# A change to a kernel

A Trainium2 kernel in Tile for eight cores. Each change is traced through the code before it is run; then its result is given, and at the end why.

## The inputs

From the reference program:

~~~python
D_MODEL = 1024
BATCH = 1
SEQ = 512
DEPTH = 1
N_HEADS = 8
HEAD_DIM = 128
GDN_WIDTH = N_HEADS * HEAD_DIM
SC_WIDTH = D_MODEL
CONV_W = 3
CHUNK = 64
D_FF = 4 * D_MODEL
LN_EPS = 1e-5
RMS_EPS = 1e-6
L2_EPS = 1e-6
DEEPNORM_ALPHA = (2 * DEPTH) ** 0.25
DEEPNORM_BETA = (8 * DEPTH) ** -0.25
IN_SPLITS = (3 * GDN_WIDTH,
             GDN_WIDTH,
             2 * N_HEADS,
             2 * N_HEADS,
             SC_WIDTH,
             SC_WIDTH,
             SC_WIDTH,
             D_MODEL,
             D_MODEL)
IN_COLS = sum(IN_SPLITS)
kernel_name = 'hybrid_gdn_shortconv_deepnorm_encoder'
_drawn_inputs = setup_float32
def setup_float32(seed: int = 0) -> dict:
    key = jax.random.key(0)
    ks = jax.random.split(key, 20)
    f32 = jnp.float32
    nrm = lambda k, shape, s: jax.random.normal(k, shape, f32) * s
    x = jax.random.normal(ks[0], (BATCH, SEQ, D_MODEL), f32)
    w_in = nrm(ks[1], (DEPTH, D_MODEL, IN_COLS), D_MODEL ** -0.5)
    conv_qkv = nrm(ks[2], (DEPTH, CONV_W, 3 * GDN_WIDTH), CONV_W ** -0.5)
    a_log = jnp.log(jax.random.uniform(ks[3], (DEPTH, 2, N_HEADS), f32, 1.0, 16.0))
    dt = jnp.exp(jax.random.uniform(ks[4], (DEPTH, 2, N_HEADS), f32,
                                    math_log(1e-3), math_log(1e-1)))
    dt_bias = dt + jnp.log(-jnp.expm1(-dt))
    gdn_norm_w = 1.0 + nrm(ks[5], (DEPTH, HEAD_DIM), 0.02)
    w_o_gdn = nrm(ks[6], (DEPTH, GDN_WIDTH, D_MODEL), GDN_WIDTH ** -0.5)
    conv_sc = nrm(ks[7], (DEPTH, CONV_W, SC_WIDTH), CONV_W ** -0.5)
    w_o_sc = nrm(ks[8], (DEPTH, SC_WIDTH, D_MODEL), SC_WIDTH ** -0.5)
    w_out = nrm(ks[9], (DEPTH, D_MODEL, D_MODEL), DEEPNORM_BETA * D_MODEL ** -0.5)
    ln1_g = 1.0 + nrm(ks[10], (DEPTH, D_MODEL), 0.02)
    ln1_b = nrm(ks[11], (DEPTH, D_MODEL), 0.02)
    w_up = nrm(ks[12], (DEPTH, D_MODEL, D_FF), D_MODEL ** -0.5)
    b_up = nrm(ks[13], (DEPTH, D_FF), 0.02)
    w_down = nrm(ks[14], (DEPTH, D_FF, D_MODEL), DEEPNORM_BETA * D_FF ** -0.5)
    b_down = nrm(ks[15], (DEPTH, D_MODEL), 0.02)
    ln2_g = 1.0 + nrm(ks[16], (DEPTH, D_MODEL), 0.02)
    ln2_b = nrm(ks[17], (DEPTH, D_MODEL), 0.02)
    return {'x': x, 'w_in': w_in, 'conv_qkv': conv_qkv, 'a_log': a_log, 'dt_bias': dt_bias,
            'gdn_norm_w': gdn_norm_w, 'w_o_gdn': w_o_gdn, 'conv_sc': conv_sc, 'w_o_sc': w_o_sc,
            'w_out': w_out, 'ln1_g': ln1_g, 'ln1_b': ln1_b, 'w_up': w_up, 'b_up': b_up,
            'w_down': w_down, 'b_down': b_down, 'ln2_g': ln2_g, 'ln2_b': ln2_b}
def setup_float32(seed=0):
    import zlib
    import numpy as np
    out = dict(_drawn_inputs(seed))
    spreads = {}
    factors = {'gdn_norm_w': 22.599,
     'ln1_g': 2.792,
     'ln1_b': 2.751,
     'b_up': 4.773,
     'b_down': 18.726,
     'ln2_g': 8.122,
     'ln2_b': 8.191}
    for name, (base, spread) in spreads.items():
        noise = np.random.default_rng([zlib.crc32(name.encode()), seed]).standard_normal(out[name].shape)
        drawn = base * np.exp(spread * noise) if base else spread * noise
        out[name] = jnp.asarray(drawn.astype(out[name].dtype))
    for name, factor in factors.items():
        out[name] = (out[name] * factor).astype(out[name].dtype)
    return out
def setup_inputs():
    return {k: jnp.asarray(v).astype(jnp.bfloat16) for k, v in setup_float32(0).items()}
~~~

## The kernel

This version passes the check below. Parts that the changes do not touch are left out, as marked.

~~~python
import contextlib
import numpy as np
import ml_dtypes
import concourse.bass as bass
from concourse import mybir
BF = mybir.dt.bfloat16
F32 = mybir.dt.float32
AF = mybir.ActivationFunctionType
OP = mybir.AluOpType
ALPHA = 2.0 ** 0.25
GROUPS = [list(range(8))]
AXES = ("core_a", "core_b", "hbm")
LEVELS = (2, 4, 8, 16, 32, 64)
def input_shard_spec():
    return {
        "w_up": (None, None, AXES),
        "b_up": (None, AXES),
        "w_down": (None, AXES, None),
    }
def _const_table():
    idx = np.arange(128)
    eye = np.eye(128)
# ... lines 23 to 32 left out
    for d in range(2):
        for s in LEVELS:
            low = (idx // s) % 2 == 0
            f = low if d == 0 else ~low
            near = (idx[:, None] // (2 * s)) == (idx[None, :] // (2 * s))
            m = eye - (near & ~f[:, None] & f[None, :])
            cols.append(m[:, f])
    cols.append(((idx[:, None] - idx[None, :]) % 16 == 0) / 1024.0)
    cols.append((idx[:, None] == idx[None, :] // 16) * 1.0)
    return np.concatenate(cols, axis=1).astype(ml_dtypes.bfloat16)
def kernel(tc, ins, outs):
    nc = tc.nc
    V, S, G, PE = nc.vector, nc.scalar, nc.gpsimd, nc.tensor
# ... lines 46 to 49 left out
    with contextlib.ExitStack() as st:
        sb = st.enter_context(tc.sbuf_pool(name="sb", bufs=1))
        ps = st.enter_context(tc.psum_pool(name="ps", bufs=1))
        def T(shape, dt=BF, name=None, tag=None, bufs=1):
            if tag is None:
                return sb.tile(shape, dt, name=name)
            return sb.tile(shape, dt, name=name, tag=tag, bufs=bufs)
        cnt = [0]
        def P(tag, dt=F32, bufs=2):
            cnt[0] += 1
            shape = [128, 512] if dt == F32 else [128, 1024]
            return ps.tile(shape, dt, tag=tag, bufs=bufs, name="%s_%d" % (tag, cnt[0]))
        oA = T([128, 8, 64], name="oA")
# ... lines 63 to 71 left out
        semof = {id(t): s for t, s in zip(dests, cc.sems)}
        def send(dst, src, dst_ap=None, **kw):
            sem = semof[id(dst)]
            inc = cc.remote_dma_broadcast_einops(dst[:] if dst_ap is None else dst_ap, src, remote_sem=sem, **kw)
            cc.wait_inc(sem, inc, acquire=[dst[:]])
        st.enter_context(tc.manual_schedule())
        wm = T([128, 512], name="wm")
        V.memset(wm[:], 0.0)
        epsln = T([128, 1], F32, name="epsln")
        V.memset(epsln[:], 1e-5)
        warm = T([128, 4], F32, name="warm")
        S.activation(warm[:, 0:1], epsln[:], AF.Softplus)
        vpid = nc.vector.partition_id()
        def spin(p, n, cols=512):
            for _ in range(n):
                PE.matmul(p[:, 0:cols], lhsT=wm[:, 0:128], rhs=wm[:, 0:cols], start=True, stop=True)
# ... lines 88 to 91 left out
        G.affine_select(out=ident[:], in_=ident[:], compare_op=OP.not_equal, fill=1.0, base=0,
                        pattern=[[-1, 128]], channel_multiplier=1)
# ... lines 94 to 96 left out
        for d in range(2):
            t = T([128, 128], name="tri%d" % d)
            sgn = 1 if d == 0 else -1
            G.affine_select(out=t[:], in_=ones32[:], compare_op=OP.is_ge, fill=0.0, base=0,
                            pattern=[[sgn, 128]], channel_multiplier=-sgn)
            tri.append(t)
        rows = T([64, 128], name="rows")
        G.memset(rows[:], 0.0)
        rms1 = T([128, 128], name="rms1")
        G.memset(rms1[:], 1.0 / 128)
        mean1 = T([128, 128], name="mean1")
        G.memset(mean1[:], 1.0 / 1024)
        onec = T([128, 1], name="onec")
        G.memset(onec[:], 1.0)
        epsq = T([128, 1], F32, name="epsq")
        G.memset(epsq[:], 128e-6 * 4e-6)
        ecst = T([128, 16], F32, name="ecst")
        G.memset(ecst[:], float(np.e))
        halfc = T([128, 4], F32, name="halfc")
        G.memset(halfc[:], 0.5)
        xrt = T([128, 4, 1024], name="xrt", tag="xr")
        xr = [xrt[:, i] for i in range(4)]
        for i in range(4):
            nc.sync.dma_start(out=xr[i], in_=x[i * 128:(i + 1) * 128, :])
        wab = T([128, 8, 32], name="wab")
        nc.sync.dma_start(out=wab[:], in_=w_in[:, 4096:4128].rearrange("(k p) c -> p k c", p=128))
        pid = nc.sync.partition_id()
        rowt = T([64, 1024], name="rowt")
        adt = T([128, 2, 16], name="adt")
        S.dma_start(out=adt[:, 0, :], in_=ins["a_log"][0:1].rearrange("o d h -> o (d h)").to_broadcast([128, 16]))
        S.dma_start(out=adt[:, 1, :], in_=ins["dt_bias"][0:1].rearrange("o d h -> o (d h)").to_broadcast([128, 16]))
        S.dma_start(out=rowt[0:9, :], in_=ins["conv_qkv"][0].rearrange("t (g c) -> (t g) c", g=3))
        S.dma_start(out=rowt[32:35, :], in_=ins["conv_sc"][0])
        rowb = T([32, 128], name="rowb")
        def load_w(name, col, width=128, n=1):
            t = T([128, 8, width], name=name, tag="w%d" % width, bufs=7 if width == 128 else 1)
            src = w_in[:, bass.ds(pid * width + col, width)].rearrange("(k p) c -> p k c", p=128)
            for h in range(n):
                ks = slice(h * 8 // n, (h + 1) * 8 // n)
                nc.sync.dma_start(out=t[:, ks, :], in_=src[:, ks, :])
            return t
        wk = load_w("wk", 1024, n=2)
        ctab = T([128, 1664], name="ctab")
# ... lines 140 to 154 left out
        nc.sync.dma_start(out=rq[:, 1, :], in_=ins["b_down"][0].rearrange("(q c) -> q c", q=8))
        def load_big(name, src, n, tag=None):
            t = T([128, 8, 1024], name=name, tag=tag)
            v = src.rearrange("(k p) c -> p k c", p=128)
            step = 8 // n
            for i in range(n):
                nc.sync.dma_start(out=t[:, i * step:(i + 1) * step, :], in_=v[:, i * step:(i + 1) * step, :])
            return t
        wosc = load_big("wosc", ins["w_o_sc"][0], 2, tag="wb")
        wog = load_big("wog", ins["w_o_gdn"][0], 2)
# ... lines 165 to 170 left out
        for j, nm in enumerate(("ln2_g", "ln2_b")):
            nc.sync.dma_start(out=ln2[:, j, :], in_=ins[nm][0].rearrange("(q c) -> q c", q=8).unsqueeze(1).to_broadcast([8, 16, 128]))
        big = [ctab[:, d * 128:(d + 1) * 128] for d in range(2)]
        nident = ctab[:, 256:384]
        m1 = [ctab[:, 384 + d * 128:384 + (d + 1) * 128] for d in range(2)]
        lvm = [[ctab[:, 640 + (d * 6 + l) * 64:640 + (d * 6 + l + 1) * 64] for l in range(6)] for d in range(2)]
        def bc(ap, n):
            return ap.unsqueeze(1).to_broadcast([128, n, ap.shape[-1]])
        def bl(ap, n):
            return ap.unsqueeze(2).to_broadcast([128, ap.shape[-1], n])
        def c4(ap):
            return ap.rearrange("p (c t) -> p c t", c=4)
        def mm(o, l, r, a=True, z=True, **kw):
            PE.matmul(o, lhsT=l, rhs=r, start=a, stop=z, **kw)
        def ck(c):
            return slice(c * 128, (c + 1) * 128)
        eA16 = T([128, 16], F32, name="eA16")
        G.tensor_tensor(eA16[:], ecst[:], adt[:, 0, :], op=OP.pow)
        xT = T([128, 8, 512], name="xT")
        for i in range(4):
            for h, (tag, eng) in enumerate((("z", V.tensor_copy), ("u", S.copy))):
                p = P(tag, BF)
                for k in range(4):
                    PE.transpose(p[:, ck(k)], xr[i][:, ck(h * 4 + k)], ident[:])
                eng(xT[:, h * 4:h * 4 + 4, ck(i)], p[:, 0:512].rearrange("p (k t) -> p k t", k=4))
        pab = P("g")
        for c in range(4):
            for k in range(8):
                mm(pab[:, c * 32:(c + 1) * 32], xT[:, k, ck(c)], wab[:, k, :], k == 0, k == 7)
        adsel = T([128, 4], F32, name="adsel")
        V.tensor_copy(adsel[:, 2:4].unsqueeze(2), adt[:, 1, :].rearrange("p (d h) -> p d h", d=2)[:, :, bass.ds(vpid, 1)])
        V.tensor_copy(adsel[:, 0:2].unsqueeze(2), eA16[:].rearrange("p (d h) -> p d h", d=2)[:, :, bass.ds(vpid, 1)])
        V.tensor_copy(rows[0:9, :].unsqueeze(1), rowt[0:9, :].rearrange("p (h c) -> p h c", h=8)[:, bass.ds(vpid, 1), :])
        V.tensor_copy(rows[32:35, :].unsqueeze(1), rowt[32:35, :].rearrange("p (h c) -> p h c", h=8)[:, bass.ds(vpid, 1), :])
        abv = pab[:, 0:128].rearrange("p (c y h) -> p y c h", c=4, y=4)
        absel = T([128, 4, 4], F32, name="absel")
        V.tensor_copy(absel[:].unsqueeze(3), abv[:, :, :, bass.ds(vpid, 1)])
        sm = T([128, 4, 8], F32, name="sm")
        av, sp, g8, binv = (sm[:, i, :] for i in range(4))
        V.tensor_tensor(av.rearrange("p (d c) -> p d c", d=2), absel[:, 0:2, :], bl(adsel[:, 2:4], 4), op=OP.add)
        eb = T([128, 8], F32, name="eb")
        V.tensor_scalar(eb[:].rearrange("p (d c) -> p d c", d=2), absel[:, 2:4, :], -1.0, 80.0, op0=OP.mult, op1=OP.min)
        S.activation(sp, av, AF.Softplus)
        S.activation(eb[:], eb[:], AF.Exp)
        ghi = T([128, 8], name="ghi")
        glo = T([128, 8], name="glo")
        V.scalar_tensor_tensor(g8.rearrange("p (d c) -> p d c", d=2), sp.rearrange("p (d c) -> p d c", d=2), -1.0,
                               bl(adsel[:, 0:2], 4), op0=OP.mult, op1=OP.mult)
        V.tensor_copy(ghi[:], g8)
        V.tensor_tensor(glo[:], g8, ghi[:], op=OP.subtract)
        prow = P("g", BF)
        PE.transpose(prow[:, 0:64], rows[:], ident[0:64, 0:64])
        cw = T([128, 64], F32, name="cw")
        V.tensor_copy(cw[:], prow[:, 0:64])
        def taps(cols, name, eng=G):
            t = T([128, 3, 128], name=name)
            for j, c in enumerate(cols):
                eng.tensor_scalar(t[:, j, :], ident[:], cw[:, c:c + 1], None, op0=OP.mult)
            return t
        tk = taps((1, 4, 7), "tk", V)
        tq = taps((0, 3, 6), "tq")
        def proj(p, w, ks, off=0):
            for k in ks:
                mm(p[:], w[:, k, off:off + 128], xT[:, k, :], k == 0, k == 7)
        def conv(y, t, src):
            mm(y[:], t[:, 1, :], src[:], True, False)
            mm(y[:, 1:512], t[:, 0, :], src[:, 0:511], False, False)
            mm(y[:, 0:511], t[:, 2, :], src[:, 1:512], False, True)
        def silu2(y, r):
            th = T([128, 512], F32, name=r.name + "t", tag="ct", bufs=2)
            S.activation(th[:], y[:], AF.Tanh, scale=0.5)
            V.scalar_tensor_tensor(r[:], th[:], 1.0, y[:], op0=OP.add, op1=OP.mult)
        env = {}
        kT, qT, vT = (T([128, 512], name=n) for n in ("kT", "qT", "vT"))
        jobs, pending = [], []
        def flush():
            while pending:
                pending.pop(0)()
        def bg(n=1):
            for _ in range(n):
                if not jobs:
                    return
                dep, fn = jobs.pop(0)
                if dep:
                    flush()
                e = fn()
                if e:
                    pending.append(e)
        def add(fn, dep=False):
            jobs.append((dep, fn))
        def add_proj(w, evac, off=0):
            box = {}
            def step(j):
                if j == 0:
                    box["p"] = P("pj")
                proj(box["p"], w, (2 * j, 2 * j + 1), off)
                return (lambda: evac(box["p"])) if j == 3 else None
            return [lambda j=j: step(j) for j in range(4)]
        def raw(name):
            def evac(p):
                env[name] = T([128, 512], name=name, tag="cs", bufs=2)
                S.copy(env[name][:], p[:])
            return evac
        def j_conv(tf, name, r):
            def run():
                y = P("g")
                conv(y, tf(), env[name])
                return lambda: silu2(y, r)
            return run
        def j_tok(srcT, name, scale=None):
            def run():
                p = P("g", BF)
                for c in range(4):
                    PE.transpose(p[:, ck(c)], srcT[:, ck(c)], ident[:])
                def evac():
                    t = env[name] = T([128, 4, 128], name=name)
                    if scale is None:
                        S.copy(t[:], c4(p[:, 0:512]))
                    else:
                        V.tensor_tensor(t[:], c4(p[:, 0:512]), bl(scale(), 128), op=OP.mult)
                return evac
            return run
        def j_keys():
            run = j_tok(kT, "ktok")()
            def evac():
                run()
                srt = env["srt"] = T([128, 4], F32, name="srt")
                G.tensor_tensor(srt[:], ssp[:], halfc[:], op=OP.pow)
                G.tensor_tensor(srt[:], srt[:], halfc[:], op=OP.mult)
                for nm, row in (("ke", 0), ("kd", 1)):
                    env[nm] = []
                    for d in range(2):
                        t = T([128, 4, 128], name="%s%d" % (nm, d))
                        lo = (1 if nm == "ke" else 0) if d == 0 else (0 if nm == "ke" else 1)
                        G.tensor_tensor(t[:, lo:lo + 3], env["ktok"][:, lo:lo + 3], bl(egx[:, row, d * 4 + lo:d * 4 + lo + 3], 128), op=OP.mult)
                        env[nm].append(t)
                dg, dgl = env["dg"], env["dgl"] = [], []
                for d in range(2):
                    t = T([128, 2, 128], name="dgl%d" % d)
                    for i in range(2):
                        G.tensor_scalar(t[:, i, :], ident[:], egx[:, 2, d * 4 + 1 + i:d * 4 + 2 + i], None, op0=OP.mult)
                    dgl.append(t)
                for d in range(2):
                    t = T([128, 4, 128], name="dg%d" % d)
                    lo = 1 - d
                    G.tensor_tensor(t[:, lo:lo + 3], bc(ident[:], 3), bl(egx[:, 0, d * 4 + lo:d * 4 + lo + 3], 128), op=OP.mult)
                    dg.append(t)
            return evac
        def j_att():
            pa = P("g")
            for c in range(4):
                mm(pa[:, ck(c)], kT[:, ck(c)], qT[:, ck(c)])
            def evac():
                env["AT"] = []
                for d in range(2):
                    t = T([128, 4, 128], name="AT%d" % d)
                    V.tensor_tensor(t[:], c4(pa[:]), dti[d][:], op=OP.mult)
                    env["AT"].append(t)
                q2 = env["q2"] = T([128, 512], name="q2")
                S.activation(q2[:], qT[:], AF.Square, scale=0.128)
            return evac
        def e_z(pz):
            zt = T([128, 512], F32, name="zt", tag="ct", bufs=2)
            S.activation(zt[:], pz[:], AF.Tanh, scale=0.5)
            zz = T([128, 512], F32, name="zz", tag="ct", bufs=2)
            S.activation(zz[:], pz[:], AF.Copy, scale=env["nwh"][:])
            zg = env["zg"] = T([128, 512], name="zg")
            V.scalar_tensor_tensor(zg[:], zt[:], 1.0, zz[:], op0=OP.add, op1=OP.mult)
        def e_scc(p):
            env["scc"] = T([128, 512], name="scc")
            S.copy(env["scc"][:], p[:])
        def e_scx(p):
            env["prod"] = T([128, 512], name="prod")
            V.tensor_tensor(env["prod"][:], p[:], env["scc"][:], op=OP.mult)
        def j_csc():
            y = P("g")
            conv(y, tsc, env["prod"])
            def evac():
                env["scy"] = T([128, 512], F32, name="scy", tag="ct", bufs=2)
                S.copy(env["scy"][:], y[:])
            return evac
        def e_scb(p):
            scT = T([128, 512], name="scT")
            V.tensor_tensor(scT[:], p[:], env["scy"][:], op=OP.mult)
            send(scA, scT[:], rearrange="R p (g S a) -> S p R (g a)", sizes={"g": 4, "a": 16})
        def e_gate(b):
            def evac(p):
                if b == 0:
                    env["gs"], env["gt"] = T([128, 2, 512], name="gs"), T([128, 2, 512], name="gt")
                gs, gt = env["gs"], env["gt"]
                S.activation(gt[:, b, :], p[:], AF.Tanh, scale=0.5)
                V.tensor_scalar(gs[:, b, :], gt[:, b, :], 0.5, 0.5, op0=OP.mult, op1=OP.add)
                if b:
                    send(gA, gs[:].rearrange("p b t -> p (b t)"), dst_ap=gA[:].rearrange("p r b t -> p r (b t)"),
                         rearrange="R p (g S a) -> S p R (g a)", sizes={"g": 8, "a": 16})
                    S.activation(warm[:, 1:2], gs[:, 1, 0:1], AF.Abs_reciprocal_sqrt, bias=epsln[:])
            return evac
        def f_small():
            prow = P("g", BF)
            PE.transpose(prow[:, 0:21], rowb[0:21, :], ident[0:21, 0:21])
            cb = T([128, 21], F32, name="cb")
            V.tensor_copy(cb[:], prow[:, 0:21])
            nwh = T([128, 1], F32, name="nwh")
            V.tensor_scalar(nwh[:], cb[:, 20:21], 0.5, None, op0=OP.mult)
            b1c = T([128, 8], name="b1c")
            V.tensor_copy(b1c[:], cb[:, 8:16])
            xmy = T([128, 8, 64], name="xmy")
            V.tensor_copy(xmy[:].rearrange("p k (g a) -> p (k g) a", g=4).unsqueeze(2),
                          xT[:].rearrange("p k (g s a) -> p (k g) s a", g=4, a=16)[:, :, bass.ds(vpid, 1), :])
            env.update(cb=cb, nwh=nwh, b1c=b1c, xmy=xmy)
            yield
        def j_small():
            for _ in f_small():
                pass
        Q, VV, Z = add_proj(wq, raw("qs")), add_proj(wv, raw("vs_")), add_proj(wz, e_z)
        CC, CX, CB = add_proj(wscc, e_scc), add_proj(wscx, e_scx), add_proj(wscb, e_scb)
        G0, G1 = add_proj(wg, e_gate(0)), add_proj(wg, e_gate(1), 128)
        D = True
        for fn, dep in ((Q[0], 0), (Q[1], 0), (Q[2], 0), (Q[3], 0), (VV[0], 0), (VV[1], 0), (VV[2], 0), (VV[3], 0),
                        (j_conv(lambda: tq, "qs", qT), D), (j_small, 0), (Z[0], 0), (Z[1], 0), (j_conv(lambda: tv, "vs_", vT), D), (j_keys, 0), (Z[2], 0),
                        (Z[3], 0), (j_att, D), (j_tok(qT, "qtok"), 0), (G0[0], D), (G0[1], 0),
                        (j_tok(vT, "vs", lambda: env["srt"][:]), 0), (G0[2], 0), (G0[3], 0), (G1[0], D), (G1[1], 0), (G1[2], 0),
                        (G1[3], 0), (CC[0], D), (CC[1], 0), (CC[2], 0), (CC[3], 0), (CX[0], D), (CX[1], 0), (CX[2], 0),
                        (CX[3], 0), (CB[0], D), (CB[1], 0), (j_csc, D), (CB[2], 0), (CB[3], 0)):
            add(fn, bool(dep))
        kp = P("pj")
        proj(kp, wk, range(8))
        ks = T([128, 512], name="ks", tag="cs", bufs=2)
        S.copy(ks[:], kp[:])
        zf = [[T([128, 4, 128], name="zf%d_%d" % (d, l), tag="zf%d" % (d * 6 + l)) for l in range(6)] for d in range(2)]
        def zinit(ls, eng):
            for l in ls:
                for d in range(2):
                    eng.tensor_copy(zf[d][l][:], bc(ident[:], 4))
# ... lines 405 to 412 left out
        ngc = T([128, 8], F32, name="ngc")
        V.tensor_scalar(ngc[:], pgc[:, 0:8], -1.0, None, op0=OP.mult)
        V.tensor_copy(gex[:, 0, :], pgc[:, 0:8])
        V.tensor_copy(gex[:, 2, :], pgc[:, 8:16])
        V.tensor_tensor(gex[:, 1, :], gex[:, 2, :], gex[:, 0, :], op=OP.subtract)
        V.tensor_scalar(binv, eb[:], 1.0, None, op0=OP.add)
        egx = T([128, 3, 8], F32, name="egx")
        S.activation(egx[:], gex[:], AF.Exp)
        dti = []
        tv = taps((2, 5, 8), "tv", V)
        zinit((2, 3), V)
        def decay_mm(d):
            p = P("z")
            for c in range(4):
                n = d * 4 + c
                mm(p[:, ck(c)], ghi[:, n:n + 1].to_broadcast([128, 128]), tri[d][:], True, False)
                mm(p[:, ck(c)], glo[:, n:n + 1].to_broadcast([128, 128]), tri[d][:], False, False)
                mm(p[:, ck(c)], ident[:], big[d], False, True)
            return p
        def decay_exp(d, p, cs):
            if not cs[0]:
                dti.append(T([128, 4, 128], name="dti%d" % d))
            for c in cs:
                S.activation(dti[d][:, c, :], p[:, ck(c)], AF.Exp, bias=ngc[:, d * 4 + c:d * 4 + c + 1])
        pd0 = decay_mm(0)
        yk = P("g")
        conv(yk, tk, ks)
        pd1 = decay_mm(1)
        silu2(yk, kT)
# ... lines 442 to 444 left out
        decay_exp(1, pd1, (0, 1, 2, 3))
        bg(2)
        pg = P("g")
        for c in range(4):
# ... lines 449 to 456 left out
            Tm.append(T([128, 4, 128], name="Tm%d" % d, tag="Tm%d" % d))
            U.append(T([128, 4, 128], name="U%d" % d))
        ssp = T([128, 4], F32, name="ssp")
        V.tensor_scalar(ssp[:], pss[:, 0:4], 4e-6, None, op0=OP.add)
        ai = T([128, 8], F32, name="ai")
        V.tensor_tensor(ai[:].rearrange("p (d c) -> p d c", d=2), binv.rearrange("p (d c) -> p d c", d=2),
                        bc(ssp[:], 2), op=OP.mult)
        aa = T([128, 8], F32, name="aa")
        V.reciprocal(aa[:], ai[:])
        bg(2)
        def nmat(d):
            for c in range(4):
                V.scalar_tensor_tensor(N[d][:, c, :], pg[:, ck(c)], aa[:, d * 4 + c:d * 4 + c + 1], dti[d][:, c, :],
                                       op0=OP.mult, op1=OP.mult)
            V.tensor_tensor(nm_[d][:], N[d][:], bc(m1[d], 4), op=OP.mult)
            G.affine_select(out=N[d][:], in_=N[d][:], compare_op=OP.not_equal, fill=1.0, base=0,
                            pattern=[[0, 4], [-1, 128]], channel_multiplier=1)
            p = P("u")
            mm(c4(p[:]), ident[:], bc(ident[:], 4), True, False)
            for c in range(4):
                mm(p[:, ck(c)], nm_[d][:, c, :], ident[:], False, c == 3)
            S.copy(Tm[d][:], c4(p[:]))
        nmat(0)
        bg(2)
        nmat(1)
        for d in range(2):
            V.tensor_tensor(U[d][:], nm_[d][:], bc(ident[:], 4), op=OP.add)
        zinit((4, 5), G)
        tsc = taps((32, 33, 34), "tsc")
        flush()
        def half(ap, s, hf):
            return ap.rearrange("p c (q two s) -> p c q two s", two=2, s=s)[:, :, :, hf, :]
        def half1(ap, s, hf):
            return ap.rearrange("p (q two s) -> p q two s", two=2, s=s)[:, :, hf, :]
        FH = [(0, 1), (1, 0)]
        for l, s in enumerate(LEVELS):
            pz, pu = [], []
            for d in range(2):
                F, H = FH[d]
                p = P("z")
                for c in range(4):
                    mm(p[:, c * 64:(c + 1) * 64], N[d][:, c, :], half1(Tm[d][:, c, :], s, F))
                pz.append(p)
            for d in range(2):
                F, H = FH[d]
                V.tensor_tensor(half(zf[d][l][:], s, F), pz[d][:, 0:256].rearrange("p (c q s) -> p c q s", c=4, s=s),
                                bc(lvm[d][l], 4).rearrange("p c (q s) -> p c q s", s=s), op=OP.mult)
            bg(2)
            for d in range(2):
                F, H = FH[d]
                z = zf[d][l]
                p = P("u")
                if s < 64:
                    for c in range(4):
                        mm(p[:, 256 + c * 64:256 + (c + 1) * 64], U[d][:, c, :], half1(z[:, c, :], s, F))
                for c in range(4):
                    mm(p[:, c * 64:(c + 1) * 64], z[:, c, :], half1(U[d][:, c, :], s, H))
                pu.append(p)
            for d in range(2):
                F, H = FH[d]
                if s < 64:
                    (S.copy if d == 0 else V.tensor_copy)(half(Tm[d][:], s, F), pu[d][:, 256:512].rearrange("p (c q s) -> p c q s", c=4, s=s))
            for d in range(2):
                F, H = FH[d]
                S.copy(half(U[d][:], s, H), pu[d][:, 0:256].rearrange("p (c q s) -> p c q s", c=4, s=s))
            bg(2)
            flush()
        na = T([128, 8], F32, name="na")
        V.tensor_scalar(na[:], aa[:], -1.0, None, op0=OP.mult)
        while "vs" not in env:
            bg(1)
            flush()
        ke, kd, dg, dgl, AT, qtok, vs, q2 = (env[n] for n in ("ke", "kd", "dg", "dgl", "AT", "qtok", "vs", "q2"))
        un, wn, pw, pn = [], [], [], []
        LO = [1, 0]
        for d in range(2):
            p = P("z")
            for c in range(4):
                mm(p[:, ck(c)], U[d][:, c, :], vs[:, c, :])
            pn.append(p)
            p = P("g")
            for c in range(LO[d], LO[d] + 3):
                mm(p[:, ck(c)], U[d][:, c, :], ke[d][:, c, :])
            pw.append(p)
            un.append(T([128, 4, 128], name="un%d" % d, tag="Tm%d" % d))
            wn.append(T([128, 4, 128], name="wn%d" % d, tag="N%d" % d))
        V.tensor_tensor(un[0][:], c4(pn[0][:]), bl(aa[:, 0:4], 128), op=OP.mult)
        for c in range(3):
            S.activation(wn[1][:, c, :], pw[1][:, ck(c)], AF.Copy, scale=na[:, 4 + c:5 + c])
        V.tensor_tensor(wn[0][:, 1:4], c4(pw[0][:])[:, 1:4], bl(na[:, 1:4], 128), op=OP.mult)
        V.tensor_tensor(un[1][:], c4(pn[1][:]), bl(aa[:, 4:8], 128), op=OP.mult)
        bg(1)
        order = [[0, 1, 2, 3], [3, 2, 1, 0]]
        SS = [{}, {}]
        MT = []
        def state(d, i):
            c = order[d][i]
            p = P("z")
            mm(p[:, 0:128], kd[d][:, c, :], un[d][:, c, :], True, i == 0)
            if i:
                mm(p[:, 0:128], MT[d][:, c - 1, :], SS[d][c][:], False, True)
            s_ = T([128, 128], name="S%d_%d" % (d, i))
            (S.copy if d == 0 else V.tensor_copy)(s_[:], p[:, 0:128])
            SS[d][order[d][i + 1]] = s_
        def trans(d):
            p = P("u")
            for c in (1, 2):
                mm(p[:, ck(c)], ident[:], dgl[d][:, c - 1, :], True, False)
                mm(p[:, ck(c)], wn[d][:, c, :], kd[d][:, c, :], False, True)
            m = T([128, 2, 128], name="MT%d" % d)
            (V.tensor_copy if d == 0 else S.copy)(m[:], c4(p[:])[:, 1:3])
            MT.append(m)
        PT = []
        def reads(d):
            p = P("g")
            lo = LO[d]
            for c in range(lo, lo + 3):
                mm(p[:, ck(c)], qtok[:, c, :], dg[d][:, c, :], True, False)
                mm(p[:, ck(c)], wn[d][:, c, :], AT[d][:, c, :], False, True)
            t = T([128, 512], name="PT%d" % d)
            S.copy(t[:, lo * 128:lo * 128 + 384], p[:, lo * 128:lo * 128 + 384])
            PT.append(t)
        state(0, 0)
        trans(0)
        state(1, 0)
        trans(1)
        reads(0)
        state(0, 1)
        reads(1)
        state(1, 1)
        po = [P("u"), P("u")]
        for h in range(2):
            mm(po[h][:, 0:256], wm[:, 0:128], wm[:, 0:256])
        for c in range(4):
            for d in range(2):
                mm(po[c // 2][:, ck(c % 2)], un[d][:, c, :], AT[d][:, c, :], False, False, skip_group_check=True)
        state(0, 2)
        state(1, 2)
        bg(1)
        for c, d in ((1, 0), (2, 1), (1, 1), (2, 0), (0, 1), (3, 0)):
            mm(po[c // 2][:, ck(c % 2)], SS[d][c][:], PT[d][:, ck(c)], False, False, skip_group_check=True)
        zg = env["zg"]
        cb, b1c, xmy = env["cb"], env["b1c"], env["xmy"]
        o2 = T([128, 512], name="o2", tag="zf0")
        rs = T([128, 512], name="rs", tag="zf1")
        og = T([128, 512], name="og", tag="zf2")
        oT = T([128, 512], name="oT", tag="zf3")
        hs = [slice(0, 256), slice(256, 512)]
        prs = [P("z"), P("z")]
        for h in range(2):
            mm(prs[h][:, 0:256], rms1[:], q2[:, hs[h]], True, False)
        for h in range(2):
            S.activation(o2[:, hs[h]], po[h][:, 0:256], AF.Square)
            V.tensor_tensor(og[:, hs[1 - h]], po[1 - h][:, 0:256], zg[:, hs[1 - h]], op=OP.mult)
        for h in range(2):
            mm(prs[h][:, 0:256], rms1[:], o2[:, hs[h]], False, True)
            S.activation(rs[:, hs[h]], prs[h][:, 0:256], AF.Abs_reciprocal_sqrt, bias=epsq[:])
            V.tensor_tensor(oT[:, hs[h]], og[:, hs[h]], rs[:, hs[h]], op=OP.mult)
        send(oA, oT[:], rearrange="R p (g S a) -> S p R (g a)", sizes={"g": 4, "a": 16})
        while jobs:
            bg(1)
        flush()
        xpad = T([128, 4, 8, 2, 16], name="xpad", tag="w128", bufs=7)
        G.memset(xpad[:], 0.0)
        rowq = T([8, 128], F32, name="rowq")
        V.scalar_tensor_tensor(rowq[:], rq[:, 0, :], ALPHA, rq[:, 1, :], op0=OP.mult, op1=OP.add)
        sel8 = T([8, 128], F32, name="sel8")
        V.tensor_copy(sel8[:], ctab[0:8, 1536:1664])
        avg8 = T([128, 128], F32, name="avg8")
        V.tensor_copy(avg8[:], ctab[:, 1408:1536])
        dga = T([128, 8, 128], name="dga", tag="w128", bufs=7)
        for k in range(8):
            G.tensor_scalar(dga[:, k, :], ident[:], cb[:, k:k + 1], ALPHA, op0=OP.mult, op1=OP.mult)
        gAv = gA[:].rearrange("p r b f -> p (r b f)")
        def yhalf(w, act, h, tag):
            p = P(tag)
            for f in range(4):
                ff = h * 4 + f
                for k in range(8):
                    PE.matmul(p[:, f * 64:(f + 1) * 64], lhsT=w[:, k, ff * 128:(ff + 1) * 128], rhs=act[:, k, :], start=k == 0, stop=k == 7)
            return p
        ybg = T([128, 512], name="ybg")
        pbu = P("u")
# ... lines 640 to 642 left out
        bup = T([128, 4], F32, name="bup")
        V.tensor_tensor(bup[:], pbu[:, 0:4], cb[:, 16:20], op=OP.add)
        for k in range(8):
            if k % 2:
                V.tensor_scalar(wup[:, k, :], wup[:, k, :], cb[:, k:k + 1], None, op0=OP.mult)
            else:
                S.activation(wup[:, k, :], wup[:, k, :], AF.Copy, scale=cb[:, k:k + 1])
        for h in range(2):
# ... lines 651 to 654 left out
        for h in range(2):
            sl = slice(h * 256, (h + 1) * 256)
            p = yhalf(wog, oA, h, "pj")
            V.tensor_tensor(mixf[:, sl], p[:, 0:256], gAv[:, sl], op=OP.mult)
            V.tensor_tensor(mix[:, sl], mixf[:, sl], ybg[:, sl], op=OP.add)
        px1 = [P("g"), P("g")]
        for h in range(2):
# ... lines 662 to 713 left out
        def up(g):
            hTs[g] = hT = T([128, 4, 128], name="hT%d" % g, tag="w128", bufs=7)
            hr = T([128, 4, 128], name="hr%d" % g, tag="w128", bufs=7)
            for e in range(2):
                p = P("pj")
                for f in (2 * e, 2 * e + 1):
                    for k in range(8):
                        mm(p[:, (f % 2) * 128:(f % 2 + 1) * 128].rearrange("p (r t) -> p r t", r=8),
                           wup[:, k, f * 128:(f + 1) * 128], x1A[g][:, :, k, :], k == 0, k == 7)
                for f in (2 * e, 2 * e + 1):
                    S.activation(hr[:, f, :], p[:, (f % 2) * 128:(f % 2 + 1) * 128], AF.Relu, bias=bup[:, f:f + 1])
                V.tensor_tensor(hT[:, 2 * e:2 * e + 2, :], hr[:, 2 * e:2 * e + 2, :], hr[:, 2 * e:2 * e + 2, :], op=OP.mult)
        def down(g, c):
            if c == 0:
                pts[g] = T([128, 1024], name="part%d" % g, tag="xrp", bufs=2)
            p = P("g")
            for f in range(4):
                mm(p[:], hTs[g][:, f, :], wdn[:, f, c * 512:(c + 1) * 512], f == 0, f == 3)
            (S.copy if c == 0 else V.tensor_copy)(pts[g][:, c * 512:(c + 1) * 512], p[:])
            if c:
                send(rcv[g], pts[g][:], rearrange="R (S a) (q c) -> S (q a) R c", sizes={"a": 16, "q": 8})
        def last_a(g):
            px = xs[g][:, 0:128]
            for r in range(8):
                mm(px, ident[:], rcv[g][:, r, :], False, r == 7)
            s1 = T([128, 2], F32, name="s1_%d" % g)
            V.tensor_reduce(s1[:, 0:1], px, axis=mybir.AxisListType.X, op=OP.add)
            s2 = T([128, 1], F32, name="s2_%d" % g)
            sq = T([128, 128], F32, name="sq%d" % g, tag="sq", bufs=2)
            S.activation(sq[:], px, AF.Square, accum_out=s2[:])
            sts[g] = [s1, s2]
        def last_b(g):
            s1, s2 = sts[g]
            pm = xs[g][:, 256:258]
            mm(pm[:, 0:1], avg8[:], s1[:, 0:1])
            mm(pm[:, 1:2], avg8[:], s2[:])
            m_ = T([128, 2], F32, name="mean_%d" % g)
            V.tensor_copy(m_[:], pm)
            v_ = T([128, 1], F32, name="var_%d" % g)
            V.scalar_tensor_tensor(v_[:], m_[:, 0:1], m_[:, 0:1], m_[:, 1:2], op0=OP.mult, op1=OP.subtract)
            r_ = T([128, 1], F32, name="rstd_%d" % g)
            S.activation(r_[:], v_[:], AF.Abs_reciprocal_sqrt, scale=-1.0, bias=epsln[:])
            sts[g] += [m_, r_]
        def last_c(g):
            _, _, m_, r_ = sts[g]
            x2c = T([128, 128], F32, name="x2c_%d" % g, tag="x2c", bufs=2)
            V.scalar_tensor_tensor(x2c[:], xs[g][:, 0:128], m_[:, 0:1], ln2[:, 0, :], op0=OP.subtract, op1=OP.mult)
            fin = T([128, 128], name="fin%d" % g)
            V.scalar_tensor_tensor(fin[:], x2c[:], r_[:], ln2[:, 1, :], op0=OP.mult, op1=OP.add)
            send(outb[g], fin[:], repeat="R (q a) c -> S (R a) (q c)", sizes={"q": 8, "a": 16})
            nc.sync.dma_start(out=out[g * 128:(g + 1) * 128, :], in_=outb[g][:])
# ... lines 765 to 789 left out
~~~

## The check

Each version is built for the chip and then run in the instruction-level simulator with its race detector on. The run must end, and the outputs must be finite and agree with the reference within bounds. A version can fail by a data race, a semaphore race, a deadlock, NaN or inf, wrong values, a read of memory that it has not written, or a refusal by the build. The simulator fills memory that was never written with NaN and refuses most reads of bytes that still belong to an earlier tile. Tile gives a tile its slot at its first write; tiles of one tag take their slots in the order in which the code first writes them, while other ready work may be reordered; a deadlock over slots is found when the kernel is built. The race detector takes semaphore waits and drains, with what follows from them, as order. Queue order serves between TensorE's matmuls and transposes, except in the row-tile case below; on another engine it does not order a compute instruction's write after an earlier compute instruction's read, whatever the distance. It also counts as data races, when nothing orders them, two engines on one PSUM bank and 32-partition quadrant, reads included; two matmuls from different row tiles of one tiling mode into one bank and quadrant; and two Pool instructions in which different Q7 cores both read or both write the same 16 partitions, the cores being counted from each operand's start partition. A wait on an engine's compute instruction covers its earlier compute instructions. Most reads of SBUF or PSUM bytes last written under another tensor's name are refused, padding included.

## Change 1, to the kernel above

~~~diff
--- before.py
+++ after.py
@@ -110,7 +110,7 @@
         G.memset(onec[:], 1.0)
         epsq = T([128, 1], F32, name="epsq")
         G.memset(epsq[:], 128e-6 * 4e-6)
-        ecst = T([128, 16], F32, name="ecst")
+        ecst = T([128, 2], F32, name="ecst")
         G.memset(ecst[:], float(np.e))
         halfc = T([128, 4], F32, name="halfc")
         G.memset(halfc[:], 0.5)
@@ -184,8 +184,6 @@
             PE.matmul(o, lhsT=l, rhs=r, start=a, stop=z, **kw)
         def ck(c):
             return slice(c * 128, (c + 1) * 128)
-        eA16 = T([128, 16], F32, name="eA16")
-        G.tensor_tensor(eA16[:], ecst[:], adt[:, 0, :], op=OP.pow)
         xT = T([128, 8, 512], name="xT")
         for i in range(4):
             for h, (tag, eng) in enumerate((("z", V.tensor_copy), ("u", S.copy))):
@@ -197,9 +195,12 @@
         for c in range(4):
             for k in range(8):
                 mm(pab[:, c * 32:(c + 1) * 32], xT[:, k, ck(c)], wab[:, k, :], k == 0, k == 7)
-        adsel = T([128, 4], F32, name="adsel")
-        V.tensor_copy(adsel[:, 2:4].unsqueeze(2), adt[:, 1, :].rearrange("p (d h) -> p d h", d=2)[:, :, bass.ds(vpid, 1)])
-        V.tensor_copy(adsel[:, 0:2].unsqueeze(2), eA16[:].rearrange("p (d h) -> p d h", d=2)[:, :, bass.ds(vpid, 1)])
+        adsel = T([128, 2], F32, name="adsel")
+        V.tensor_copy(adsel[:].unsqueeze(2), adt[:, 1, :].rearrange("p (d h) -> p d h", d=2)[:, :, bass.ds(vpid, 1)])
+        alsel = T([128, 2], F32, name="alsel")
+        V.tensor_copy(alsel[:].unsqueeze(2), adt[:, 0, :].rearrange("p (d h) -> p d h", d=2)[:, :, bass.ds(vpid, 1)])
+        aexp = T([128, 2], F32, name="aexp")
+        G.tensor_tensor(aexp[:], ecst[:], alsel[:], op=OP.pow)
         V.tensor_copy(rows[0:9, :].unsqueeze(1), rowt[0:9, :].rearrange("p (h c) -> p h c", h=8)[:, bass.ds(vpid, 1), :])
         V.tensor_copy(rows[32:35, :].unsqueeze(1), rowt[32:35, :].rearrange("p (h c) -> p h c", h=8)[:, bass.ds(vpid, 1), :])
         abv = pab[:, 0:128].rearrange("p (c y h) -> p y c h", c=4, y=4)
@@ -207,7 +208,7 @@
         V.tensor_copy(absel[:].unsqueeze(3), abv[:, :, :, bass.ds(vpid, 1)])
         sm = T([128, 4, 8], F32, name="sm")
         av, sp, g8, binv = (sm[:, i, :] for i in range(4))
-        V.tensor_tensor(av.rearrange("p (d c) -> p d c", d=2), absel[:, 0:2, :], bl(adsel[:, 2:4], 4), op=OP.add)
+        V.tensor_tensor(av.rearrange("p (d c) -> p d c", d=2), absel[:, 0:2, :], bl(adsel[:], 4), op=OP.add)
         eb = T([128, 8], F32, name="eb")
         V.tensor_scalar(eb[:].rearrange("p (d c) -> p d c", d=2), absel[:, 2:4, :], -1.0, 80.0, op0=OP.mult, op1=OP.min)
         S.activation(sp, av, AF.Softplus)
@@ -215,7 +216,7 @@
         ghi = T([128, 8], name="ghi")
         glo = T([128, 8], name="glo")
         V.scalar_tensor_tensor(g8.rearrange("p (d c) -> p d c", d=2), sp.rearrange("p (d c) -> p d c", d=2), -1.0,
-                               bl(adsel[:, 0:2], 4), op0=OP.mult, op1=OP.mult)
+                               bl(aexp[:], 4), op0=OP.mult, op1=OP.mult)
         V.tensor_copy(ghi[:], g8)
         V.tensor_tensor(glo[:], g8, ghi[:], op=OP.subtract)
         prow = P("g", BF)
@@ -322,9 +323,11 @@
                 mm(pa[:, ck(c)], kT[:, ck(c)], qT[:, ck(c)])
             def evac():
                 env["AT"] = []
+                att = T([128, 4, 128], name="att")
+                S.copy(att[:], c4(pa[:]))
                 for d in range(2):
                     t = T([128, 4, 128], name="AT%d" % d)
-                    V.tensor_tensor(t[:], c4(pa[:]), dti[d][:], op=OP.mult)
+                    G.tensor_tensor(t[:], att[:], dti[d][:], op=OP.mult)
                     env["AT"].append(t)
                 q2 = env["q2"] = T([128, 512], name="q2")
                 S.activation(q2[:], qT[:], AF.Square, scale=0.128)
@@ -335,20 +338,24 @@
             zz = T([128, 512], F32, name="zz", tag="ct", bufs=2)
             S.activation(zz[:], pz[:], AF.Copy, scale=env["nwh"][:])
             zg = env["zg"] = T([128, 512], name="zg")
-            V.scalar_tensor_tensor(zg[:], zt[:], 1.0, zz[:], op0=OP.add, op1=OP.mult)
+            G.tensor_scalar(zt[:], zt[:], 1.0, None, op0=OP.add)
+            G.tensor_tensor(zg[:], zt[:], zz[:], op=OP.mult)
         def e_scc(p):
             env["scc"] = T([128, 512], name="scc")
             S.copy(env["scc"][:], p[:])
         def e_scx(p):
             env["prod"] = T([128, 512], name="prod")
             V.tensor_tensor(env["prod"][:], p[:], env["scc"][:], op=OP.mult)
-        def j_csc():
-            y = P("g")
-            conv(y, tsc, env["prod"])
-            def evac():
-                env["scy"] = T([128, 512], F32, name="scy", tag="ct", bufs=2)
-                S.copy(env["scy"][:], y[:])
-            return evac
+            sc_conv()
+        def sc_conv():
+            prod = env["prod"]
+            scy, yl, yr = (T([128, 512], F32, name=n) for n in ("scy", "scyl", "scyr"))
+            G.tensor_scalar(scy[:], prod[:], cw[:, 33:34], None, op0=OP.mult)
+            G.tensor_scalar(yl[:, 1:512], prod[:, 0:511], cw[:, 32:33], None, op0=OP.mult)
+            G.tensor_scalar(yr[:, 0:511], prod[:, 1:512], cw[:, 34:35], None, op0=OP.mult)
+            G.tensor_tensor(scy[:, 1:512], scy[:, 1:512], yl[:, 1:512], op=OP.add)
+            G.tensor_tensor(scy[:, 0:511], scy[:, 0:511], yr[:, 0:511], op=OP.add)
+            env["scy"] = scy
         def e_scb(p):
             scT = T([128, 512], name="scT")
             V.tensor_tensor(scT[:], p[:], env["scy"][:], op=OP.mult)
@@ -363,7 +370,6 @@
                 if b:
                     send(gA, gs[:].rearrange("p b t -> p (b t)"), dst_ap=gA[:].rearrange("p r b t -> p r (b t)"),
                          rearrange="R p (g S a) -> S p R (g a)", sizes={"g": 8, "a": 16})
-                    S.activation(warm[:, 1:2], gs[:, 1, 0:1], AF.Abs_reciprocal_sqrt, bias=epsln[:])
             return evac
         def f_small():
             prow = P("g", BF)
@@ -386,13 +392,10 @@
         CC, CX, CB = add_proj(wscc, e_scc), add_proj(wscx, e_scx), add_proj(wscb, e_scb)
         G0, G1 = add_proj(wg, e_gate(0)), add_proj(wg, e_gate(1), 128)
         D = True
-        for fn, dep in ((Q[0], 0), (Q[1], 0), (Q[2], 0), (Q[3], 0), (VV[0], 0), (VV[1], 0), (VV[2], 0), (VV[3], 0),
-                        (j_conv(lambda: tq, "qs", qT), D), (j_small, 0), (Z[0], 0), (Z[1], 0), (j_conv(lambda: tv, "vs_", vT), D), (j_keys, 0), (Z[2], 0),
-                        (Z[3], 0), (j_att, D), (j_tok(qT, "qtok"), 0), (G0[0], D), (G0[1], 0),
-                        (j_tok(vT, "vs", lambda: env["srt"][:]), 0), (G0[2], 0), (G0[3], 0), (G1[0], D), (G1[1], 0), (G1[2], 0),
-                        (G1[3], 0), (CC[0], D), (CC[1], 0), (CC[2], 0), (CC[3], 0), (CX[0], D), (CX[1], 0), (CX[2], 0),
-                        (CX[3], 0), (CB[0], D), (CB[1], 0), (j_csc, D), (CB[2], 0), (CB[3], 0)):
-            add(fn, bool(dep))
+        vtok = j_tok(vT, "vs", lambda: env["srt"][:])
+        for fn in (*Q, *VV, j_conv(lambda: tq, "qs", qT), j_keys, j_small, Z[0], Z[1], Z[2], Z[3], j_conv(lambda: tv, "vs_", vT), G0[0],
+                   j_att, G0[1], G0[2], G0[3], j_tok(qT, "qtok"), vtok, G1[0], G1[1], G1[2], G1[3], *CC, *CX, *CB):
+            add(fn)
         kp = P("pj")
         proj(kp, wk, range(8))
         ks = T([128, 512], name="ks", tag="cs", bufs=2)
@@ -463,7 +466,7 @@
                         bc(ssp[:], 2), op=OP.mult)
         aa = T([128, 8], F32, name="aa")
         V.reciprocal(aa[:], ai[:])
-        bg(2)
+        flush()
         def nmat(d):
             for c in range(4):
                 V.scalar_tensor_tensor(N[d][:, c, :], pg[:, ck(c)], aa[:, d * 4 + c:d * 4 + c + 1], dti[d][:, c, :],
@@ -473,6 +476,7 @@
                             pattern=[[0, 4], [-1, 128]], channel_multiplier=1)
             p = P("u")
             mm(c4(p[:]), ident[:], bc(ident[:], 4), True, False)
+            bg(2 if d == 0 else 0)
             for c in range(4):
                 mm(p[:, ck(c)], nm_[d][:, c, :], ident[:], False, c == 3)
             S.copy(Tm[d][:], c4(p[:]))
@@ -482,13 +486,12 @@
         for d in range(2):
             V.tensor_tensor(U[d][:], nm_[d][:], bc(ident[:], 4), op=OP.add)
         zinit((4, 5), G)
-        tsc = taps((32, 33, 34), "tsc")
-        flush()
         def half(ap, s, hf):
             return ap.rearrange("p c (q two s) -> p c q two s", two=2, s=s)[:, :, :, hf, :]
         def half1(ap, s, hf):
             return ap.rearrange("p (q two s) -> p q two s", two=2, s=s)[:, :, hf, :]
         FH = [(0, 1), (1, 0)]
+        FILL = ((2, 3), (2, 2), (2, 3), (2, 2), (2, 2), (2, 2))
         for l, s in enumerate(LEVELS):
             pz, pu = [], []
             for d in range(2):
@@ -501,7 +504,8 @@
                 F, H = FH[d]
                 V.tensor_tensor(half(zf[d][l][:], s, F), pz[d][:, 0:256].rearrange("p (c q s) -> p c q s", c=4, s=s),
                                 bc(lvm[d][l], 4).rearrange("p c (q s) -> p c q s", s=s), op=OP.mult)
-            bg(2)
+            flush()
+            bg(FILL[l][0])
             for d in range(2):
                 F, H = FH[d]
                 z = zf[d][l]
@@ -519,13 +523,10 @@
             for d in range(2):
                 F, H = FH[d]
                 S.copy(half(U[d][:], s, H), pu[d][:, 0:256].rearrange("p (c q s) -> p c q s", c=4, s=s))
-            bg(2)
-            flush()
+            bg(FILL[l][1])
         na = T([128, 8], F32, name="na")
         V.tensor_scalar(na[:], aa[:], -1.0, None, op0=OP.mult)
-        while "vs" not in env:
-            bg(1)
-            flush()
+        S.activation(warm[:, 1:2], env["gs"][:, 1, 0:1], AF.Abs_reciprocal_sqrt, bias=epsln[:])
         ke, kd, dg, dgl, AT, qtok, vs, q2 = (env[n] for n in ("ke", "kd", "dg", "dgl", "AT", "qtok", "vs", "q2"))
         un, wn, pw, pn = [], [], [], []
         LO = [1, 0]
@@ -545,7 +546,7 @@
             S.activation(wn[1][:, c, :], pw[1][:, ck(c)], AF.Copy, scale=na[:, 4 + c:5 + c])
         V.tensor_tensor(wn[0][:, 1:4], c4(pw[0][:])[:, 1:4], bl(na[:, 1:4], 128), op=OP.mult)
         V.tensor_tensor(un[1][:], c4(pn[1][:]), bl(aa[:, 4:8], 128), op=OP.mult)
-        bg(1)
+        bg(2)
         order = [[0, 1, 2, 3], [3, 2, 1, 0]]
         SS = [{}, {}]
         MT = []
@@ -578,8 +579,10 @@
             PT.append(t)
         state(0, 0)
         trans(0)
+        bg(1)
         state(1, 0)
         trans(1)
+        flush()
         reads(0)
         state(0, 1)
         reads(1)
@@ -592,7 +595,7 @@
                 mm(po[c // 2][:, ck(c % 2)], un[d][:, c, :], AT[d][:, c, :], False, False, skip_group_check=True)
         state(0, 2)
         state(1, 2)
-        bg(1)
+        bg(2)
         for c, d in ((1, 0), (2, 1), (1, 1), (2, 0), (0, 1), (3, 0)):
             mm(po[c // 2][:, ck(c % 2)], SS[d][c][:], PT[d][:, ck(c)], False, False, skip_group_check=True)
         zg = env["zg"]
~~~

### Trace

1. The diff in order, without judgement.
   - `ecst` shrinks to [128, 2]; `eA16` goes; `adsel` becomes [128, 2]; `alsel` and `aexp` are new.
   - The two consumers change to `bl(adsel[:], 4)` and `bl(aexp[:], 4)`.
   - `j_att` evacuates PSUM through a new `att` on ScalarE and multiplies on Pool.
   - `e_z` moves its gate to Pool in two instructions.
   - `j_csc` (tag "g" PSUM, tag "ct" `scy`) is replaced by `sc_conv` on Pool with three new F32 tiles; `tsc` is dropped.
   - The table-warming activation moves after the level loop.
   - The job list loses every `dep` flag and is reordered: `j_keys` now stands directly before `j_small`.
   - `bg`/`flush` calls move: `flush()` after `aa`, `bg(2)` inside `nmat(0)`, `flush()` plus `FILL` counts per level, later `bg(2)`, `bg(1)`, `flush()`, `bg(2)`.

2. Does the selection before the power change values? `alsel` takes columns (d, vpid) of `adt[:, 0, :]`, cast to F32, and `aexp` is e to that power, [128, 2] in d order. `bl(..., 4)` gives [128, 2, 4], as `g8` viewed "p (d c)" needs. `adsel[:]` now holds the old columns 2:4. Writers precede readers, under the same names. Closed by `G.tensor_tensor(aexp[:], ecst[:], alsel[:], op=OP.pow)`.

3. Are the new Pool operands legal? `att` is SBUF, written by `S.copy(att[:], c4(pa[:]))`, so Pool sees no PSUM. `zt` and `zz` are SBUF F32, and `zt` is changed in place at identical addresses. `prod` is SBUF bf16; `cw[:, 33:34]` is an F32 [P, 1] scalar. All start at partition 0, so each Q7 core keeps its own 16 partitions; the Trainium skill's GPSIMD page gives core k partitions 16k to 16k+15.

4. Is `sc_conv` the same convolution? The old taps were columns 32, 33, 34, with tap 0 on `src[:, 0:511]` into `y[:, 1:512]`. The new code writes `yl[:, 1:512]` from `prod[:, 0:511]` with column 32, and `yr[:, 0:511]` from `prod[:, 1:512]` with column 34. The adds read exactly columns 1:512 and 0:511, so `yl` column 0 and `yr` column 511, never written, are never read. Values agree.

5. Job indices in the new list: Q 0-3, VV 4-7, conv q 8, `j_keys` 9, `j_small` 10, Z 11-14, conv v 15, G0[0] 16, `j_att` 17, G0[1..3] 18-20, qtok 21, vtok 22, G1 23-26, CC 27-30, CX 31-34, CB 35-38. The printed `bg` calls before level 0 are 2 + 2 + 2 = 6. Lines 405 to 412, 442 to 444 and 449 to 456 are left out; no `bg` in them is assumed.

6. Does every evacuation run before the job that needs it?
   - Jobs 0-5 run before level 0; level 0's `flush()` makes `env["qs"]`.
   - `bg(2)` runs 6, 7; `bg(3)` runs 8, 9, 10. conv q finds `qs`.
   - Level 1 flushes `vs_`, the q activation and the keys, then runs 11-14.
   - Level 2 flushes `e_z`, whose `nwh` came from job 10, then runs 15, 16 and 17, 18, 19. conv v finds `vs_`; `j_att` finds `qT`.
   - Level 3 flushes, then runs 20, 21 and 22, 23. Level 4 runs 24-27; level 5's flush runs `e_gate(1)`, then 28-31.
   - After the loop `env["gs"][:, 1, 0:1]` is written. `bg(2)` runs 32, 33; `bg(1)` runs 34; `flush()` runs `e_scc` before `e_scx`; then the CB jobs, and `e_scb` at the last flush finds `env["scy"]`.
   
   Python order holds throughout.

7. With the flags gone, do pending jobs fit the PSUM slots? Tag "pj" has two: Q's tile and VV's are open together, then level 0 flushes; later at most two are open between flushes (G1 and CC at level 4, CC and CX at the end). It fits.

8. Tag "g" also has two slots, by `def P(tag, dt=F32, bufs=2)`. At level 0, `bg(3)`:
   - Job 8: `y = P("g")`, written by `conv`; its readers, inside `silu2`, stay in `pending`. Slot A.
   - Job 9: `j_tok(kT, "ktok")()` does `p = P("g", BF)`, written by four transposes; its reader stays in `pending`. Slot B (`pg` is released by the last read in `nmat(1)`).
   - Job 10: `j_small` runs `f_small` to its end: `prow = P("g", BF)`, then `PE.transpose(prow[:, 0:21], ...)`. This third tile needs slot A or slot B; slot A is freed only by the Tanh and the `V.scalar_tensor_tensor` of `silu2`.

   The next `flush()` stands in level 1, after level 1's `pz` matmuls and its two `V.tensor_tensor` into `zf`.

9. Does that close a cycle? `V.tensor_copy(cb[:], prow[:, 0:21])` is in the VectorE order before the `silu2` multiply and waits for the transpose. If the transpose had to take slot A, it would wait for that multiply. With slot A there would be a second ring: level 1's `zf` multiplies precede `silu2` on VectorE and need level 1's matmuls, which would stand behind the blocked transpose on TensorE. If only slot A could serve, neither ring would open in program order.

10. Could reordering open it? The `silu2` instructions need only `y`, already written, so a scheduler free to lift them ahead of the `cb` copy would escape. The code enters `tc.manual_schedule()` before all of this, which points to the written order being kept. The old list fits that reading: `j_small` followed conv q with only two "g" tiles open, conv v and `j_keys` were a pair, and `j_att` carried a flag that flushed before its own "g" tile.

11. Would hidden `bg` calls change step 8? One or two more jobs earlier still leave 8, 9 and 10 between level 0's flush and level 1's. With three more, job 8 would be flushed at level 0 first and the third tile would fit. The design of `FILL` (job 34 just before the last state flush) suits zero.

12. Other "g" groups: conv v with `j_att` in level 2, qtok with vtok in level 3, each two. Only level 0 holds three.

13. Weighing. The arithmetic, names and operands of the moved code close. The one fault followed to an end is three "g" tiles on two slots with the first one's readers written after the third one's users: if the third tile must take slot A, a slot cycle, which the build would find. The remaining doubt is which slot the third tile takes, whether the scheduler may lift `silu2`, and the left-out lines. The forecast is a deadlock over slots.

Verdict before the run: it deadlocks (chance of passing: 30 in 100).

### Result

The version passed the check.

## Why change 1 passed

A near version was refused by the build:

~~~text
ValueError: I-654: Engine Pool is invalid for TensorScalarPtr instruction. Must be DVE. A scalar_tensor_tensor runs only on the Vector engine (DVE), and the compiler refuses the program. Use nc.vector.scalar_tensor_tensor
~~~

From that version to this one:

~~~diff
--- before.py
+++ after.py
@@ -339,5 +339,6 @@
             S.activation(zz[:], pz[:], AF.Copy, scale=env["nwh"][:])
             zg = env["zg"] = T([128, 512], name="zg")
-            G.scalar_tensor_tensor(zg[:], zt[:], 1.0, zz[:], op0=OP.add, op1=OP.mult)
+            G.tensor_scalar(zt[:], zt[:], 1.0, None, op0=OP.add)
+            G.tensor_tensor(zg[:], zt[:], zz[:], op=OP.mult)
         def e_scc(p):
             env["scc"] = T([128, 512], name="scc")
@@ -349,11 +350,10 @@
         def sc_conv():
             prod = env["prod"]
-            ya, yb, scy = (T([128, 512], F32, name=n, tag="sc", bufs=2) for n in ("scya", "scyb", "scyc"))
-            G.tensor_scalar(ya[:], prod[:], cw[:, 33:34], None, op0=OP.mult)
-            for src, dst, off, col in ((ya, yb, 0, 32), (yb, scy, 1, 34)):
-                o, i = slice(1 - off, 512 - off), slice(off, 511 + off)
-                G.scalar_tensor_tensor(dst[:, o], prod[:, i], cw[:, col:col + 1], src[:, o], op0=OP.mult, op1=OP.add)
-                e = slice(0, 1) if off == 0 else slice(511, 512)
-                G.tensor_copy(dst[:, e], src[:, e])
+            scy, yl, yr = (T([128, 512], F32, name=n) for n in ("scy", "scyl", "scyr"))
+            G.tensor_scalar(scy[:], prod[:], cw[:, 33:34], None, op0=OP.mult)
+            G.tensor_scalar(yl[:, 1:512], prod[:, 0:511], cw[:, 32:33], None, op0=OP.mult)
+            G.tensor_scalar(yr[:, 0:511], prod[:, 1:512], cw[:, 34:35], None, op0=OP.mult)
+            G.tensor_tensor(scy[:, 1:512], scy[:, 1:512], yl[:, 1:512], op=OP.add)
+            G.tensor_tensor(scy[:, 0:511], scy[:, 0:511], yr[:, 0:511], op=OP.add)
             env["scy"] = scy
         def e_scb(p):
~~~

The place where it could most easily have broken is the gate and the convolution moved to Pool. Before the change, `e_z` ran a fused `V.scalar_tensor_tensor`. On Pool it is now split: `G.tensor_scalar(zt[:], zt[:], 1.0, None, op0=OP.add)`, then `G.tensor_tensor(zg[:], zt[:], zz[:], op=OP.mult)`. `sc_conv` likewise uses only `tensor_scalar` and `tensor_tensor`.

The near version called `G.scalar_tensor_tensor` in `e_z` and in each of the two trips of the loop in `sc_conv`. The build refused it with I-654: a scalar_tensor_tensor runs only on the Vector engine. That rule comes from the message.

The values survive the split. `(zt + 1) * zz` is formed in F32, and `scy` is written over all 512 columns before each shifted add, so columns 0 and 511 keep their two terms and the unwritten edges of `yl` and `yr` are never read.

The three "g" tiles of level 0 form no dependency cycle: slot B's tile is read only by `S.copy(t[:], c4(p[:, 0:512]))`, and neither that copy nor anything ahead of it on ScalarE needs `prow`. So slot B can be freed in the written order, and `prow` can take it. That `prow` took slot B is likely; the run does not show it.

On a chip. No chip run of this version is shown, and a pass in the simulator leaves that open.

The trace in hindsight. Steps 8 and 9 followed only slot A, and the verdict went wrong with them. They took the later place of `silu2` for a cycle and did not ask when slot B comes free. First writes of one tag keep the code's order, and under `tc.manual_schedule()` each engine keeps the written order. Following the edges shows no ring: `prow` can take slot B; the release of slot B waits for the four transposes of `j_tok(kT, "ktok")` and for `S.copy(t[:], c4(p[:, 0:512]))`; the instructions ahead of that copy on ScalarE, among them the `vs_` copy and the Tanh of `y`, do not wait for `prow`. Step 9's two rings exist only if the third tile must take slot A, and step 13 rested on them.

Step 3 checked memory and start partitions of the Pool operands, but not whether each instruction form exists on Pool, which is what refused the near version. The job counts in steps 5 to 8 hold for the printed `bg` calls.

To carry over. When elementwise work moves from Vector to Pool, check each instruction form against the engine, since a scalar_tensor_tensor is refused there. When more tiles of a tag are open than it has slots, call it a deadlock only if none of the slots can come free before the later tile is written, counting the data and any written order to which `tc.manual_schedule()` holds the engines.
